# A change to a kernel

A Trainium2 kernel in Tile. Each change is traced through the code before it is run; then its result is given, and at the end why.

## The inputs

From the reference program:

~~~python
D_MODEL = 1024
BATCH = 1
SEQ = 256
DEPTH = 1
ATT_HEADS = 8
ATT_HEAD_DIM = 128
ATT_WIDTH = ATT_HEADS * ATT_HEAD_DIM
MOBA_BLOCK = 256
MOBA_TOPK = 3
Q_CHUNK = 128
ROPE_THETA = 500000.0
ROPE_DIM = ATT_HEAD_DIM // 4
GDN_HEADS = 8
GDN_KDIM = 128
GDN_VDIM = 128
GDN_KWIDTH = GDN_HEADS * GDN_KDIM
GDN_VWIDTH = GDN_HEADS * GDN_VDIM
CONV_WIDTH = 4
GDN_CHUNK = 64
EPS = 1e-6
NEG = -1e30
IN_SPLITS = [ATT_WIDTH, ATT_WIDTH, ATT_WIDTH, ATT_WIDTH,
             GDN_KWIDTH, GDN_KWIDTH, GDN_VWIDTH, GDN_VWIDTH,
             GDN_HEADS, GDN_HEADS,
             D_MODEL, D_MODEL]
IN_COLS = int(sum(IN_SPLITS))
IN_OFFSETS = [int(o) for o in np.cumsum(IN_SPLITS)[:-1]]
kernel_name = "moba_gdn_gated_hybrid_block"
_drawn_inputs = setup_inputs
def setup_inputs(seed: int = 0) -> dict:
    key = jax.random.key(seed)
    ks = jax.random.split(key, 12)
    conv_ch = 2 * GDN_KWIDTH + GDN_VWIDTH
    x = jax.random.normal(ks[0], (BATCH, SEQ, D_MODEL), jnp.float32)
    pre_norm_w = 1.0 + 0.05 * jax.random.normal(ks[1], (DEPTH, D_MODEL), jnp.float32)
    w_in = jax.random.normal(ks[2], (DEPTH, D_MODEL, IN_COLS), jnp.float32) * D_MODEL ** -0.5
    conv_w = jax.random.normal(ks[3], (DEPTH, CONV_WIDTH, conv_ch), jnp.float32) * CONV_WIDTH ** -0.5
    a_log = jnp.log(jax.random.uniform(ks[4], (DEPTH, GDN_HEADS), jnp.float32, 1.0, 16.0))
    dt = jnp.exp(jax.random.uniform(ks[5], (DEPTH, GDN_HEADS), jnp.float32,
                                    float(np.log(1e-3)), float(np.log(1e-1))))
    dt_bias = dt + jnp.log(-jnp.expm1(-dt))
    gdn_norm_w = 1.0 + 0.05 * jax.random.normal(ks[6], (DEPTH, GDN_VDIM), jnp.float32)
    w_branch_a = jax.random.normal(ks[7], (DEPTH, ATT_WIDTH, D_MODEL), jnp.float32) * ATT_WIDTH ** -0.5
    w_branch_b = jax.random.normal(ks[8], (DEPTH, GDN_VWIDTH, D_MODEL), jnp.float32) * GDN_VWIDTH ** -0.5
    w_out = jax.random.normal(ks[9], (DEPTH, D_MODEL, D_MODEL), jnp.float32) * D_MODEL ** -0.5
    post_norm_w = 1.0 + 0.05 * jax.random.normal(ks[10], (DEPTH, D_MODEL), jnp.float32)
    return {"x": x, "pre_norm_w": pre_norm_w, "w_in": w_in, "conv_w": conv_w,
            "a_log": a_log, "dt_bias": dt_bias, "gdn_norm_w": gdn_norm_w,
            "w_branch_a": w_branch_a, "w_branch_b": w_branch_b, "w_out": w_out,
            "post_norm_w": post_norm_w}
def setup_inputs(seed=0):
    import zlib
    import numpy as np
    out = dict(_drawn_inputs(seed))
    spreads = {}
    factors = {}
    for name, (base, spread) in spreads.items():
        noise = np.random.default_rng([zlib.crc32(name.encode()), seed]).standard_normal(out[name].shape)
        drawn = base * np.exp(spread * noise) if base else spread * noise
        out[name] = __import__('jax').numpy.asarray(drawn.astype(out[name].dtype))
    for name, factor in factors.items():
        out[name] = (out[name] * factor).astype(out[name].dtype)
    return out
~~~

## The kernel

This version passes the check below.

~~~python
from contextlib import ExitStack
import numpy as np
import concourse.bass as bass
import concourse.tile as tile
from concourse import mybir
from concourse._compat import with_exitstack
F32 = mybir.dt.float32
F32R = mybir.dt.float32r
I32 = mybir.dt.int32
AF = mybir.ActivationFunctionType
OP = mybir.AluOpType
P = 128
S = 256
D = 1024
H = 8
KT = D // P
NT = S // P
CW = 256
EPS = 1e-6
NEG = -1.0e30
ROPE_THETA = 500000.0
HALF = 16
QA, KA, VA, ZA, QB, KB, VB, ZB = [1024 * i for i in range(8)]
BD = 8192
GA = 8208
GB = 9232
@with_exitstack
def tile_moba_gdn_block(
    ctx: ExitStack,
    tc: tile.TileContext,
    x: bass.AP,
    pre_w: bass.AP,
    w_in: bass.AP,
    conv_w: bass.AP,
    a_log: bass.AP,
    dt_bias: bass.AP,
    gdn_w: bass.AP,
    w_a: bass.AP,
    w_b: bass.AP,
    w_out: bass.AP,
    post_w: bass.AP,
    c_sq: bass.AP,
    c_rope: bass.AP,
    out: bass.AP,
):
    nc = tc.nc
    clk = {"V": 0.0, "A": 0.0, "G": 0.0, "T": 0.0, "D": 0.0}
    cur = [0.0]
    frompe = [False]
    def run(e, cost, lat=0.16):
        s = max(clk[e], 0.0 if e == "T" and frompe[0] else cur[0])
        clk[e] = s + cost
        cur[0] = clk[e] + lat
        frompe[0] = e == "T"
    def at(t):
        cur[0] = t
        frompe[0] = False
    def size(ap):
        n = 1
        for d in ap.shape[1:]:
            n *= d
        return n
    def cost_v(op, n):
        if op in ("tensor_copy", "tensor_scalar"):
            return 0.13 + n / 1500.0
        if op == "reciprocal":
            return 0.07 + n * 0.0065
        return (0.13 if op == "scalar_tensor_tensor" else 0.07) + n / 960.0
    def cost_a(op, n):
        return 0.15 + n / 1200.0
    def cost_g(op, n):
        return 0.12 + n / 470.0 if op != "memset" else 0.1 + n / 1000.0
    class Eng:
        def __init__(self, e, eng, cost):
            self.e, self.eng, self.cost = e, eng, cost
        def __getattr__(self, op):
            fn = getattr(self.eng, op)
            def call(out, *a, **k):
                run(self.e, self.cost(op, size(out)))
                return fn(out, *a, **k)
            return call
    V = Eng("V", nc.vector, cost_v)
    A = Eng("A", nc.scalar, cost_a)
    G = Eng("G", nc.gpsimd, cost_g)
    class PE:
        def matmul(self, out, l, r, **k):
            one = l.dtype == F32R
            run("T", max(0.107, size(out) / 2350.0) if one else max(0.215, size(out) / 590.0), 0.25)
            nc.tensor.matmul(out, l, r, **k)
        def transpose(self, out, i, d):
            run("T", 0.11, 0.25)
            nc.tensor.transpose(out, i, d)
    T = PE()
    def dma(q, dst, src, after=False):
        if q is nc.gpsimd:
            run("G", 1.05, 0.0)
        s = max(clk["D"], cur[0])
        n = size(dst) * 4 * dst.shape[0]
        clk["D"] = s + n / 330000.0
        cur[0] = clk["D"] + 2.4
        q.dma_start(dst, src)
    cst = ctx.enter_context(tc.tile_pool(name="cst", bufs=1))
    big = ctx.enter_context(tc.tile_pool(name="big", bufs=9))
    dp = ctx.enter_context(tc.tile_pool(name="dp", bufs=24))
    wp = ctx.enter_context(tc.tile_pool(name="wp", bufs=4))
    tmp = ctx.enter_context(tc.tile_pool(name="tmp", bufs=2))
    psP = ctx.enter_context(tc.tile_pool(name="psP", bufs=3, space=bass.MemoryType.PSUM))
    psM = ctx.enter_context(tc.tile_pool(name="psM", bufs=5, space=bass.MemoryType.PSUM))
    dr = ctx.enter_context(tc.tile_pool(name="dr", bufs=1, space=bass.MemoryType.DRAM))
    ctx.enter_context(tc.manual_schedule())
    def bigt(name, dt=F32):
        return big.tile([P, 2048], dt, tag="big", name=name)
    def dt_(name, dt=F32):
        return dp.tile([P, 2, 256], dt, tag="d", name=name)
    def f(ap):
        return ap.bitcast(F32)
    def act(o, i, fn, **kw):
        A.activation(o, i, fn, **kw)
    tasks = []
    banks = [5]
    def tick():
        keep = cur[0], frompe[0]
        for e in list(tasks):
            if e[0] <= clk["T"]:
                step(e)
        cur[0], frompe[0] = keep
    def step(e):
        at(e[0])
        try:
            d = next(e[1])
            e[0] = clk["T"] + d if d else cur[0]
        except StopIteration:
            tasks.remove(e)
    def spawn(gen, first=True):
        keep = cur[0], frompe[0]
        e = [cur[0], gen]
        tasks.append(e)
        if first:
            step(e)
        cur[0], frompe[0] = keep
    def take(name):
        while banks[0] == 0:
            yield 0.3
        banks[0] -= 1
        return psM.tile([P, 512], F32, tag="m", name=name)
    def give():
        banks[0] += 1
    def until(cond):
        while not cond():
            yield 0.3
    flags = {}
    def done(k):
        flags[k] = cur[0]
    def need(*ks):
        while not all(k in flags for k in ks):
            yield 0.3
        t = max(flags[k] for k in ks)
        at(max(t, cur[0]))
        while clk["T"] < t:
            yield
    def drain(*ks):
        n = 0
        while not all(k in flags for k in ks):
            tick()
            clk["T"] += 0.2
            n += 1
            assert n < 5000, "stuck"
    xf = x.rearrange("b (t p) d -> p (b t) d", p=P)
    x0 = bigt("x0").rearrange("p (t d) -> p t d", t=NT)
    for t in range(NT):
        dma(nc.sync, x0[:, t, :], xf[:, t, :])
    sq = cst.tile([P, 768], F32, name="sq")
    dma(nc.scalar, sq[:, 0:128], c_sq[:, 0:128])
    par = cst.tile([P, 128], F32, name="par")
    G.memset(par, 0.0)
    dma(nc.scalar, par[97:105, :], pre_w.rearrange("o (k p) -> (o k) p", p=P))
    dma(nc.scalar, par[0:96, :], conv_w.rearrange("o w (b c) -> (o w b) c", c=P))
    dma(nc.scalar, par[96:97, :], gdn_w)
    dma(nc.gpsimd, sq[:, 128:768], c_sq[:, 128:768])
    ident = sq[:, 0:128]
    tri = sq[:, 128:256]
    mkl = sq[:, 256:384]
    mku = sq[:, 384:512]
    amask = sq[:, 512:768]
    rbd = cst.tile([P, KT, 16], F32, name="rbd")
    dma(nc.gpsimd, rbd, w_in.rearrange("(k p) c -> p k c", p=P)[:, :, BD:BD + 16])
    dtb = cst.tile([P, 2, 8], F32, name="dtb")
    dma(nc.gpsimd, dtb[:, 0, :], dt_bias.to_broadcast([P, H]))
    dma(nc.gpsimd, dtb[:, 1, :], a_log.to_broadcast([P, H]))
    ones = cst.tile([P, 2], F32, name="ones")
    G.memset(ones, 1.0)
    slots = []
    def add(kind, i, src, c0):
        slots.append((kind, i, src, c0))
    def pair(kind, o, n, src=w_in):
        for j in range(2):
            add(kind, 2 * n + j, src, o + (2 * n + j) * P)
    for n in range(4):
        pair("kb", KB, n)
        pair("qb", QB, n)
        pair("va", VA, n)
    for n in range(4):
        pair("qa", QA, n)
        pair("vb", VB, n)
        pair("zb", ZB, n)
    for k, o in (("ka", KA), ("za", ZA), ("ga", GA), ("gb", GB)):
        for n in range(4):
            pair(k, o, n)
    for n in range(8):
        add("wa", n, w_a, n * P)
        add("wb", n, w_b, n * P)
    for n in range(4):
        pair("wo", 0, n, w_out)
    NS = len(slots)
    LA = 3
    raws, wts, natw = {}, {}, {}
    def load(i):
        if i < NS:
            kind, n, src, c0 = slots[i]
            r = wp.tile([P, KT, P], F32, tag="raw", bufs=5, name=f"raw{i}")
            at(clk["T"])
            dma(nc.sync, r, src.rearrange("(k p) c -> p k c", p=P)[:, :, c0:c0 + P])
            raws[i] = r
            done(f"raw{i}")
    def prep(i):
        kind, n, src, c0 = slots[i]
        yield from need(f"raw{i}")
        r = raws.pop(i)
        if kind in ("va", "wo"):
            if n % 2 == 0:
                natw[kind, n // 2] = [bigt(f"{kind}{w}{n}", F32R).rearrange("p (k c) -> p k c", k=KT) for w in "hl"]
            c = slice((n % 2) * P, (n % 2) * P + P)
            hi, lo = (a[:, :, c] for a in natw[kind, n // 2])
        else:
            hi = wp.tile([P, KT, P], F32R, tag="hi", name=f"hi{i}")
            lo = wp.tile([P, KT, P], F32R, tag="lo", name=f"lo{i}")
            wts[i] = (hi, lo)
        act(hi, r, AF.Copy)
        yield
        if i < 48 and i % 3 == 2:
            G.tensor_tensor(lo, r, f(hi), op=OP.subtract)
        else:
            V.tensor_sub(lo, r, f(hi))
        done(f"w{i}")
        load(i + 5)
    def projT(i, rh, rl, name):
        hi, lo = wts.pop(i)
        ps = psP.tile([P, S], F32, tag="pj", name=name)
        c = 0
        for k in range(KT):
            for a, b in ((hi, rh), (hi, rl), (lo, rh)):
                T.matmul(ps, a[:, k, :], b(k), start=(c == 0), stop=(c == 3 * KT - 1))
                c += 1
                if c % 3 == 0 and c < 24:
                    tick()
        return ps
    def projN(lh, ll, t, wh, wl, name):
        ps = psP.tile([P, S], F32, tag="pj", name=name)
        c = 0
        for k in range(KT):
            for a, b in ((lh, wh), (ll, wh), (lh, wl)):
                T.matmul(ps, a(k)[:, t * P:(t + 1) * P], b[:, k, :], start=(c == 0), stop=(c == 3 * KT - 1))
                c += 1
                if c % 3 == 0 and c < 24:
                    tick()
        return ps
    def rsqrt(dst, src, n, name):
        a = tmp.tile([P, 2, 16], F32, tag="rsq", name=name)
        y, u = a[:, 0, :n], a[:, 1, :n]
        V.tensor_scalar(y.bitcast(I32), src.bitcast(I32), -0.5, float(0x5F3759DF), op0=OP.mult, op1=OP.add)
        for it in range(3):
            V.scalar_tensor_tensor(u, y, -0.5, y, op0=OP.mult, op1=OP.mult)
            V.tensor_mul(u, u, src)
            V.scalar_tensor_tensor(dst if it == 2 else y, u, 1.5, y, op0=OP.add, op1=OP.mult)
    for i in range(5):
        load(i)
    ss = cst.tile([P, 8], F32, name="ss")
    hn = bigt("hn").rearrange("p (t d) -> p t d", t=NT)
    act(hn[:, 0, :], x0[:, 0, :], AF.Square, accum_out=ss[:, 0:1])
    V.scalar_tensor_tensor(hn[:, 1, :], x0[:, 1, :], 1.0, x0[:, 1, :], op0=OP.mult, op1=OP.mult,
                           accum_out=ss[:, 1:2])
    V.tensor_scalar(ss[:, 2:4], ss[:, 0:2], 1.0 / D, EPS, op0=OP.mult, op1=OP.add)
    rsqrt(ss[:, 4:6], ss[:, 2:4], 2, "rx")
    banks[0] -= 1
    ps = psM.tile([P, 512], F32, tag="m", name="parT")
    T.transpose(ps[:, 0:128], par, ident)
    parT = cst.tile([P, 105], F32, name="parT")
    V.tensor_copy(parT, ps[:, 0:105])
    give()
    cw = parT[:, 0:96].rearrange("p (w b) -> p w b", w=4)
    gdnw = parT[:, 96:97]
    Hh = bigt("Hh", F32R).rearrange("p (k s) -> p k s", k=KT)
    Hl = bigt("Hl", F32R).rearrange("p (k s) -> p k s", k=KT)
    hh, hl = (lambda k: Hh[:, k, :]), (lambda k: Hl[:, k, :])
    for cq in range(4):
        c = slice(cq * 256, (cq + 1) * 256)
        V.tensor_scalar(hn[:, 0, c], x0[:, 0, c], ss[:, 4:5], None, op0=OP.mult)
        act(hn[:, 1, c], x0[:, 1, c], AF.Copy, scale=ss[:, 5:6])
        ps = psM.tile([P, 512], F32, tag="m", name=f"hT{cq}").rearrange("p (k s) -> p k s", k=2)
        for kk in range(2):
            for t in range(NT):
                k = cq * 2 + kk
                T.transpose(ps[:, kk, t * P:(t + 1) * P], hn[:, t, k * P:(k + 1) * P], ident)
        for kk in range(2):
            k = cq * 2 + kk
            pw_ = parT[:, 97 + k:98 + k]
            act(Hh[:, k, :], ps[:, kk, :], AF.Copy, scale=pw_)
            V.scalar_tensor_tensor(Hl[:, k, :], ps[:, kk, :], pw_, f(Hh[:, k, :]), op0=OP.mult, op1=OP.subtract)
    for i in range(LA):
        spawn(prep(i))
    sm = cst.tile([P, 20, 16], F32, name="sm")
    def sv(i):
        return sm[:, i, :].rearrange("p (t h) -> p t h", t=NT)
    (BETA, GG, GN, EG, EGL, K2, Q2, RK, RKB, CC, CE, T0, T1, T2, T3, F_, SSO, NCE) = range(18)
    Grow = bigt("Grow").rearrange("p (u s) -> p u s", u=16)
    def betadecay():
        hbd = cst.tile([P, KT, 16], F32R, name="hbd")
        lbd = cst.tile([P, KT, 16], F32R, name="lbd")
        act(hbd, rbd, AF.Copy)
        V.tensor_sub(lbd, rbd, f(hbd))
        yield
        psb = yield from take("psbd")
        i = 0
        for k in range(KT):
            for a, b in ((hbd, Hh), (hbd, Hl), (lbd, Hh)):
                T.matmul(psb[0:16, 0:S], a[:, k, :], b[:, k, :], start=(i == 0), stop=(i == 3 * KT - 1))
                i += 1
        bdT = cst.tile([16, S], F32, name="bdT")
        V.tensor_copy(bdT, psb[0:16, 0:S])
        yield
        for t in range(NT):
            T.transpose(psb[:, 256 + t * 16:256 + (t + 1) * 16], bdT[:, t * P:(t + 1) * P], ident[0:16, 0:16])
        bd = cst.tile([P, NT, 16], F32, name="bd")
        V.tensor_copy(bd, psb[:, 256:288])
        yield
        act(sv(BETA), bd[:, :, 0:8], AF.Exp, scale=-1.0)
        ea = cst.tile([P, 1, 8], F32, name="ea")
        act(ea[:, 0, :], dtb[:, 1, :], AF.Exp)
        V.tensor_tensor(sv(T0), bd[:, :, 8:16], dtb[:, 0:1, :].to_broadcast([P, NT, 8]), op=OP.add)
        V.tensor_scalar(sv(T1), sv(T0), 0.0, -1.0, op0=OP.max, op1=OP.mult)
        V.tensor_scalar(sv(T2), sv(T0), 0.0, None, op0=OP.min)
        V.tensor_tensor(sv(T2), sv(T2), sv(T1), op=OP.add)
        act(sv(T2), sv(T2), AF.Exp)
        yield
        V.tensor_scalar(sv(BETA), sv(BETA), 1.0, None, op0=OP.add)
        V.reciprocal(sv(BETA), sv(BETA))
        V.tensor_scalar(sv(T3), sv(T2), 2.0, None, op0=OP.add)
        V.reciprocal(sv(T0), sv(T3))
        V.tensor_mul(sv(T2), sv(T2), sv(T0))
        V.tensor_mul(sv(T3), sv(T2), sv(T2))
        V.tensor_scalar(sv(T0), sv(T3), 1.0 / 15.0, None, op0=OP.mult)
        for c in (13, 11, 9, 7, 5, 3):
            V.scalar_tensor_tensor(sv(T0), sv(T0), 1.0 / c, sv(T3), op0=OP.add, op1=OP.mult)
        V.scalar_tensor_tensor(sv(T0), sv(T0), 1.0, sv(T2), op0=OP.add, op1=OP.mult)
        V.scalar_tensor_tensor(sv(T1), sv(T0), -2.0, sv(T1), op0=OP.mult, op1=OP.add)
        V.tensor_tensor(sv(GG), sv(T1), ea.to_broadcast([P, NT, 8]), op=OP.mult)
        yield
        for t in range(NT):
            T.matmul(psb[:, 300 + t * 8:308 + t * 8], tri, sv(GG)[:, t, :], start=True, stop=True)
        V.tensor_copy(sm[:, GN, :], psb[:, 300:316])
        yield
        T.transpose(psb[0:16, 320:448], sm[:, GN, :], ident)
        gT = cst.tile([16, P], F32, name="gT")
        V.tensor_copy(gT, psb[0:16, 320:448])
        give()
        dg = dr.tile([16, P], F32, name="dg")
        dma(nc.gpsimd, dg, gT)
        dma(nc.gpsimd, Grow.rearrange("p u s -> p (u s)"),
                            dg.rearrange("u s -> (u s)").rearrange("(o n) -> o n", o=1).to_broadcast([P, 2048]))
        done("grow")
        act(sm[:, EG, :], sm[:, GN, :], AF.Exp)
        yield
        V.tensor_tensor(sm[:, EGL, :], Grow[:, :, 127], sm[:, GN, :], op=OP.subtract)
        yield
        act(sm[:, EGL, :], sm[:, EGL, :], AF.Exp)
    kq = [dt_(f"kq{h}").rearrange("p a (b s) -> p a b s", b=2) for h in range(H)]
    AV = [None] * H
    va = bigt("va").rearrange("p (t d) -> p t d", t=NT)
    Mall = bigt("Mall").rearrange("p (u s) -> p u s", u=16)
    Mv = Mall.rearrange("p (t h) s -> p t h s", t=NT)
    Gv = Grow.rearrange("p (t h) s -> p t h s", t=NT)
    def conv(ps, blk, dst, name, then=None):
        acc = tmp.tile([P, S], F32, tag="w1", bufs=10, name=f"acc{name}")
        th = tmp.tile([P, S], F32, tag="w1", bufs=10, name=f"th{name}")
        act(acc, ps, AF.Copy, scale=cw[:, 3, blk:blk + 1])
        for w in (2, 1, 0):
            sh = 3 - w
            V.scalar_tensor_tensor(acc[:, sh:], ps[:, :S - sh], cw[:, w, blk:blk + 1], acc[:, sh:],
                                   op0=OP.mult, op1=OP.add)
        yield
        act(th, acc, AF.Tanh, scale=0.5)
        yield
        V.scalar_tensor_tensor(dst, th.rearrange("p (t s) -> p t s", t=NT), 1.0,
                               acc.rearrange("p (t s) -> p t s", t=NT), op0=OP.add, op1=OP.mult)
        done(name)
        if then is not None:
            yield from then
    psq = psM.tile([P, 512], F32, tag="m", name="psq")
    def unit(h):
        yield from need("grow", f"k{h}", f"q{h}")
        us = slice(h, 16, 8)
        sqt = tmp.tile([P, 2, P], F32, tag="w1", bufs=10, name=f"sqt{h}")
        G.tensor_tensor(sqt, kq[h][:, :, 1, :], kq[h][:, :, 1, :], op=OP.mult)
        e = tmp.tile([P, 3, 2, P], F32, tag="E", bufs=2, name=f"E{h}")
        gb = sm[:, GN, us].unsqueeze(2).to_broadcast([P, 2, P])
        G.tensor_tensor(e[:, 2], Grow[:, us, :], gb, op=OP.subtract)
        G.tensor_tensor(e[:, 0:2], e[:, 2].unsqueeze(1).to_broadcast([P, 2, 2, P]),
                        sq[:, 256:512].rearrange("p (m s) -> p m s", m=2).unsqueeze(2).to_broadcast([P, 2, 2, P]),
                        op=OP.add)
        yield
        ps_ = yield from take(f"kk{h}")
        ps = ps_.rearrange("p (t s) -> p t s", t=NT)
        for t in range(NT):
            T.matmul(ps[:, t, :], kq[h][:, t, 0, :], kq[h][:, t, :, :], start=True, stop=True)
        yield
        AV[h] = dt_(f"AV{h}").rearrange("p a (t s) -> p a t s", t=NT)
        for t in range(NT):
            u = t * 8 + h
            V.scalar_tensor_tensor(Mall[:, u, :], ps[:, t, 0:128], 1.0, ident, op0=OP.mult, op1=OP.mult,
                                   accum_out=sm[:, K2, u:u + 1])
            T.matmul(psq[:, 2 * u:2 * u + 2], sqt[:, t, :], ones, start=True, stop=True)
        act(e[:, 0], e[:, 0], AF.Exp, scale=-1.0)
        act(e[:, 1], e[:, 1], AF.Exp)
        yield
        V.tensor_tensor(Mall[:, us, :], ps[:, :, 0:128], e[:, 0], op=OP.mult)
        V.tensor_tensor(AV[h][:, 0], ps[:, :, 128:256], e[:, 1], op=OP.mult)
        give()
        eg = tmp.tile([P, P], F32, tag="w1", bufs=10, name=f"eg{h}")
        act(eg, Grow[:, 8 + h, :], AF.Exp)
        G.tensor_tensor(kq[h][:, 1, 1, :], kq[h][:, 1, 1, :], eg, op=OP.mult)
        done(f"unit{h}")
    DT = [None]
    def inverses():
        yield from need(*[f"unit{h}" for h in range(H)])
        V.tensor_scalar(sm[:, T0, :], sm[:, K2, :], 4.0 * EPS, None, op0=OP.add)
        rsqrt(sm[:, RK, :], sm[:, T0, :], 16, "rk")
        V.tensor_mul(sm[:, RKB, :], sm[:, RK, :], sm[:, BETA, :])
        V.tensor_mul(sm[:, CC, :], sm[:, RK, :], sm[:, RKB, :])
        V.scalar_tensor_tensor(sm[:, NCE, :], sm[:, CC, :], -1.0, sm[:, EG, :], op0=OP.mult, op1=OP.mult)
        V.tensor_scalar(sm[:, RKB, :], sm[:, RKB, :], 0.5, None, op0=OP.mult)
        done("rkb")
        V.tensor_scalar(sm[:, Q2, :], psq[:, 0:32].rearrange("p (u o) -> p u o", o=2)[:, :, 0], EPS * 128.0,
                        EPS * 128.0 * 4.0 * EPS, op0=OP.mult, op1=OP.add)
        give()
        for u in range(16):
            V.tensor_scalar(Mall[:, u, :], Mall[:, u, :], sm[:, CC, u:u + 1], None, op0=OP.mult)
        dN = dr.tile([4, 16, 32, 32], F32, name="dN")
        for b in range(4):
            dma(nc.gpsimd, dN[b].rearrange("u i j -> i u j"), Mall[32 * b:32 * b + 32, :, 32 * b:32 * b + 32])
        NT_ = bigt("NtTt")
        Nt = NT_[:, 0:1024].rearrange("p (i j) -> p i j", i=32)
        Tt = NT_[:, 1024:1536].rearrange("p (c i) -> p c i", c=16)
        op = NT_[:, 1536:2048].rearrange("p (c i) -> p c i", c=16)
        dma(nc.gpsimd, Tt.rearrange("p c i -> p (c i)"), c_rope[:, 512:1024])
        for hf in range(2):
            dma(nc.gpsimd, Nt[64 * hf:64 * hf + 64].rearrange("p i j -> p (i j)"),
                                dN.rearrange("b u i j -> (b u) (i j)"))
        for b in range(4):
            G.memset(Mall[32 * b:32 * b + 32, :, 32 * b:32 * b + 32], 0.0)
        DT[0] = bigt("DT").rearrange("p (u s) -> p u s", u=16)
        G.memset(DT[0], 0.0)
        yield
        for j in range(31):
            n = 31 - j
            V.tensor_tensor(op[:, :, :n], Tt[:, :, j:j + 1].to_broadcast([P, 16, n]),
                            Nt[:, j + 1:32, j].unsqueeze(1).to_broadcast([P, 16, n]), op=OP.mult)
            V.tensor_tensor(Tt[:, :, j + 1:32], Tt[:, :, j + 1:32], op[:, :, :n], op=OP.subtract)
            yield
        dT = dr.tile([2, 4, 16, 16, 32], F32, name="dT")
        dma(nc.gpsimd, dT.rearrange("f b u c i -> (f b u) (c i)"), Tt.rearrange("p c i -> p (c i)"))
        for b in range(4):
            for hf in range(2):
                dma(nc.gpsimd, DT[0][32 * b + 16 * hf:32 * b + 16 * hf + 16, :, 32 * b:32 * b + 32],
                                    dT[hf, b].rearrange("u c i -> c u i"))
        yield
        done("dt")
    def vnat(h, v2):
        yield
        ps = yield from take(f"vT{h}")
        for t in range(NT):
            T.transpose(ps[:, t * P:(t + 1) * P], v2[:, t, :], ident)
        yield from need("rkb")
        yield
        for t in range(NT):
            u = t * 8 + h
            act(AV[h][:, 1, t, :], ps[:, t * P:(t + 1) * P], AF.Copy, scale=sm[:, RKB, u:u + 1])
        give()
        done(f"vs{h}")
    zs = [None] * H
    def zgate(dst, ps, name):
        th = tmp.tile([P, S], F32, tag="w1", bufs=10, name=f"thz{name}")
        act(th, ps, AF.Tanh, scale=0.5)
        yield
        V.scalar_tensor_tensor(dst, th, 1.0, ps, op0=OP.add, op1=OP.mult)
        done(f"z{name}")
    running = [0]
    def head(h):
        yield from need("dt", f"vs{h}")
        yield from until(lambda: running[0] < 3)
        running[0] += 1
        u0, u1 = h, 8 + h
        us = slice(h, 16, 8)
        Vs = AV[h][:, 1]
        AT = AV[h][:, 0]
        ps = yield from take(f"dl{h}")
        for t in range(NT):
            T.matmul(ps[:, t * P:(t + 1) * P], Mall[:, t * 8 + h, :], DT[0][:, t * 8 + h, :], start=True, stop=True)
        T.transpose(ps[:, 256:384], kq[h][:, 0, 0, :], ident)
        T.matmul(ps[:, 384:512], DT[0][:, u0, :], Vs[:, 0, :], start=True, stop=True)
        act(Mall[:, us, :], ps[:, 0:256].rearrange("p (t s) -> p t s", t=NT), AF.Copy)
        xz = tmp.tile([P, P], F32, tag="xz", bufs=4, name=f"xz{h}a")
        V.tensor_copy(xz, ps[:, 384:512])
        kd = tmp.tile([P, P], F32, tag="kd", bufs=3, name=f"kd{h}")
        act(kd, ps[:, 256:384], AF.Copy, scale=sm[:, EGL, u0:u0 + 1])
        yield
        def iters(u, xz, nm):
            xc = xz
            for it in range(3):
                T.matmul(ps[:, P * it:P * it + P], Mall[:, u, :], xc, start=True, stop=True)
                xn = tmp.tile([P, P], F32, tag="xn", bufs=6, name=f"xn{h}{nm}{it}")
                V.tensor_tensor(xn, xz, ps[:, P * it:P * it + P], op=OP.subtract)
                xc = xn
                yield
            return xc
        vn0 = yield from iters(u0, xz, "a")
        T.matmul(ps[:, 384:512], kd, vn0, start=True, stop=True)
        S1 = tmp.tile([P, P], F32, tag="S1", bufs=3, name=f"S1{h}")
        act(S1, ps[:, 384:512], AF.Copy)
        T.matmul(ps[:, 0:128], AT[:, 0, :], vn0, start=True, stop=True)
        jk = tmp.tile([P, P], F32, tag="w1", bufs=10, name=f"jk{h}")
        act(Vs[:, 0, :], ps[:, 0:128], AF.Copy)
        yield
        T.matmul(ps[:, 128:256], kq[h][:, 1, 0, :], S1, start=True, stop=True)
        V.scalar_tensor_tensor(Vs[:, 1, :], ps[:, 128:256], sm[:, NCE, u1:u1 + 1], Vs[:, 1, :],
                               op0=OP.mult, op1=OP.add)
        act(jk, Vs[:, 0, :], AF.Square, accum_out=sm[:, SSO, u0:u0 + 1])
        yield
        T.matmul(ps[:, 384:512], DT[0][:, u1, :], Vs[:, 1, :], start=True, stop=True)
        xz = tmp.tile([P, P], F32, tag="xz", bufs=4, name=f"xz{h}b")
        V.tensor_copy(xz, ps[:, 384:512])
        yield
        vn1 = yield from iters(u1, xz, "b")
        T.matmul(ps[:, 384:512], kq[h][:, 1, 1, :], S1, start=True, stop=False)
        T.matmul(ps[:, 384:512], AT[:, 1, :], vn1, start=False, stop=True)
        act(Vs[:, 1, :], ps[:, 384:512], AF.Copy)
        give()
        running[0] -= 1
        yield
        act(jk, Vs[:, 1, :], AF.Square, accum_out=sm[:, SSO, u1:u1 + 1])
        done(f"o{h}")
    yb = [None] * H
    ya = [None] * H
    def hilo(y, src):
        act(y[:, 0, :], src, AF.Copy)
        G.tensor_tensor(y[:, 1, :], src, f(y[:, 0, :]), op=OP.subtract)
    def ybtask():
        yield from need(*[f"o{h}" for h in range(H)])
        V.scalar_tensor_tensor(sm[:, T0, :], sm[:, SSO, :], 1.0 / 128.0, sm[:, Q2, :], op0=OP.mult, op1=OP.add)
        rsqrt(sm[:, F_, :], sm[:, T0, :], 16, "rf")
        V.tensor_scalar(sm[:, F_, :], sm[:, F_, :], 0.5, None, op0=OP.mult)
        yield
        for h in range(H):
            ps = yield from take(f"oT{h}")
            Vs = AV[h][:, 1]
            for t in range(NT):
                u = t * 8 + h
                V.tensor_scalar(Vs[:, t, :], Vs[:, t, :], sm[:, F_, u:u + 1], None, op0=OP.mult)
            yield
            for t in range(NT):
                T.transpose(ps[:, t * P:(t + 1) * P], Vs[:, t, :], ident)
            y = tmp.tile([P, S], F32, tag="w1", bufs=10, name=f"yb_{h}")
            V.scalar_tensor_tensor(y, ps[:, 0:S], gdnw, zs[h][:, 0, :], op0=OP.mult, op1=OP.mult)
            give()
            yb[h] = dt_(f"yb{h}", F32R)
            hilo(yb[h], y)
            yield
        done("yb")
    qa = [None]
    ka = [None]
    def ropetask():
        yield from need(*[f"qa{h}" for h in range(H)], *[f"ka{h}" for h in range(H)])
        rope = cst.tile([P, 2, S], F32, name="rope")
        dma(nc.gpsimd, rope.rearrange("p a s -> p (a s)"), c_rope[:, 0:512])
        dq = dr.tile([2, 8, 32, S], F32, name="dq")
        dq2 = dr.tile([2, 8, 32, S], F32, name="dq2")
        rt_ = bigt("rt").rearrange("p (i w s) -> p i w s", i=4, w=2)
        rt = [rt_[:, i] for i in range(4)]
        for w, a in enumerate((qa[0], ka[0])):
            dma(nc.gpsimd, dq[w].rearrange("h r s -> r h s"), a[0:32, :, :])
        for w in range(2):
            for a in range(2):
                dma(nc.gpsimd, rt[a][:, w, :], dq[w, :, 16 * a:16 * a + 16, :])
        yield
        cosb = rope[:, 0:1, :].to_broadcast([P, 2, S])
        sinb = rope[:, 1:2, :].to_broadcast([P, 2, S])
        G.tensor_tensor(rt[2], rt[0], cosb, op=OP.mult)
        G.tensor_tensor(rt[3], rt[1], sinb, op=OP.mult)
        G.tensor_tensor(rt[2], rt[2], rt[3], op=OP.subtract)
        G.tensor_tensor(rt[3], rt[0], sinb, op=OP.mult)
        G.tensor_tensor(rt[0], rt[1], cosb, op=OP.mult)
        G.tensor_tensor(rt[3], rt[3], rt[0], op=OP.add)
        for w in range(2):
            for a in range(2):
                dma(nc.gpsimd, dq2[w, :, 16 * a:16 * a + 16, :], rt[2 + a][:, w, :])
        for w, a in enumerate((qa[0], ka[0])):
            dma(nc.gpsimd, a[0:32, :, :], dq2[w].rearrange("h r s -> r h s"))
        yield
        done("rope")
    SC = 128.0 ** -0.5
    arun = [0]
    def att(h):
        yield from need("rope", f"za{h}")
        yield from until(lambda: arun[0] < 2)
        arun[0] += 1
        q, k = qa[0][:, h, :], ka[0][:, h, :]
        ps = yield from take(f"s{h}")
        T.matmul(ps[:, 0:128], q[:, 0:128], k[:, 0:128], start=True, stop=True)
        T.matmul(ps[:, 128:384], q[:, 128:256], k, start=True, stop=True)
        pp = tmp.tile([P, 768], F32, tag="E", bufs=2, name=f"p{h}")
        p = pp[:, 0:384]
        mx = tmp.tile([P, 8], F32, tag="mx", name=f"mx{h}")
        ab = ((0, 128), (128, 384))
        for t, (a, b) in enumerate(ab):
            V.tensor_tensor_reduce(p[:, a:b], ps[:, a:b], amask[:, 256 - (b - a):256], 1.0, NEG, op0=OP.add, op1=OP.max,
                                   accum_out=mx[:, t:t + 1])
        V.tensor_scalar(mx[:, 2:4], mx[:, 0:2], -SC, None, op0=OP.mult)
        yield
        for t, (a, b) in enumerate(ab):
            act(p[:, a:b], p[:, a:b], AF.Exp, scale=SC, bias=mx[:, 2 + t:3 + t], accum_out=mx[:, 4 + t:5 + t])
        yield
        V.reciprocal(mx[:, 6:8], mx[:, 4:6])
        for t, (a, b) in enumerate(ab):
            V.tensor_scalar(p[:, a:b], p[:, a:b], mx[:, 6 + t:7 + t], None, op0=OP.mult)
        yield
        for i in range(3):
            T.transpose(ps[:, i * P:(i + 1) * P], p[:, i * P:(i + 1) * P], ident)
        pe = pp[:, 384:768]
        act(pe, ps[:, 0:384], AF.Copy)
        yield
        hs = slice(h * P, (h + 1) * P)
        T.matmul(ps[:, 0:256], va[:, 0, hs], pe[:, 0:256], start=True, stop=False)
        T.matmul(ps[:, 128:256], va[:, 1, hs], pe[:, 256:384], start=False, stop=True)
        y = tmp.tile([P, S], F32, tag="w1", bufs=10, name=f"ya_{h}")
        V.scalar_tensor_tensor(y, ps[:, 0:256], 0.5, zs[h][:, 1, :], op0=OP.mult, op1=OP.mult)
        give()
        ya[h] = dt_(f"ya{h}", F32R)
        hilo(ya[h], y)
        arun[0] -= 1
        done(f"ya{h}")
    tg = [None] * KT
    mt = {}
    mHL = [None, None]
    def merge(n, pa, pb):
        m, y = pa, pb
        yield
    def outn(n, t, ps):
        yield
    spawn(betadecay())
    for h in range(H):
        spawn(unit(h), False)
    spawn(inverses(), False)
    for h in range(H):
        spawn(head(h), False)
    spawn(ybtask(), False)
    spawn(ropetask(), False)
    for h in range(H):
        spawn(att(h), False)
    xr = pwt = None
    ob = None
    fo = cst.tile([P, 2, 16], F32, name="fo")
    of = out.rearrange("b (t p) d -> p (b t) d", p=P)
    def final(t, n, ps):
        c = slice(n * 256, n * 256 + 256)
        jk = tmp.tile([P, S], F32, tag="w1", bufs=10, name=f"jo{t}{n}")
        act(jk, ps, AF.Square, accum_out=fo[:, t, n:n + 1])
        V.tensor_tensor(ob[:, t, c], ps, pwt[:, c], op=OP.mult)
        if n == 3:
            V.tensor_reduce(fo[:, t, 4:5], fo[:, t, 0:4], axis=mybir.AxisListType.X, op=OP.add)
            V.tensor_scalar(fo[:, t, 5:6], fo[:, t, 4:5], 1.0 / D, 4.0 * EPS, op0=OP.mult, op1=OP.add)
            rsqrt(fo[:, t, 6:7], fo[:, t, 5:6], 1, f"ro{t}")
            for q in range(2):
                c = slice(q * 512, q * 512 + 512)
                V.scalar_tensor_tensor(ob[:, t, c], ob[:, t, c], fo[:, t, 6:7], xr[:, t, c], op0=OP.mult, op1=OP.add)
                dma(nc.sync if q == 0 else nc.scalar, of[:, t, c], ob[:, t, c])
    for i, (kind, n, src, c0) in enumerate(slots):
        if i + LA < NS:
            spawn(prep(i + LA))
        drain(f"w{i}")
        at(flags[f"w{i}"])
        if kind == "wa" and n == 0:
            drain("yb", *[f"ya{h}" for h in range(H)])
        if kind in ("kb", "qb", "vb"):
            ps = projT(i, hh, hl, f"p{kind}{n}")
            if kind == "kb":
                spawn(conv(ps, 8 + n, kq[n][:, :, 0, :], f"k{n}"))
            elif kind == "qb":
                spawn(conv(ps, n, kq[n][:, :, 1, :], f"q{n}"))
            else:
                v2 = tmp.tile([P, NT, P], F32, tag="w1", bufs=10, name=f"v2{n}")
                spawn(conv(ps, 16 + n, v2, f"v{n}", vnat(n, v2)))
        elif kind in ("zb", "za"):
            w = 0 if kind == "zb" else 1
            ps = projT(i, hh, hl, f"p{kind}{n}")
            if w == 0:
                zs[n] = dt_(f"zs{n}")
            spawn(zgate(zs[n][:, w, :], ps, kind[1] + str(n)))
        elif kind in ("qa", "ka"):
            dst = qa if kind == "qa" else ka
            if n == 0:
                dst[0] = bigt(kind).rearrange("p (k s) -> p k s", k=KT)
            ps = projT(i, hh, hl, f"p{kind}{n}")
            act(dst[0][:, n, :], ps, AF.Copy)
            done(f"{kind}{n}")
        elif kind == "va":
            if n % 2 == 1:
                wh, wl = natw.pop((kind, n // 2))
                for t in range(NT):
                    ps = projN(hh, hl, t, wh, wl, f"pva{n}{t}")
                    act(va[:, t, (n // 2) * 256:(n // 2) * 256 + 256], ps, AF.Copy)
                    if t == 0:
                        tick()
        elif kind in ("ga", "gb"):
            w = 0 if kind == "ga" else 1
            if w == 0:
                tg[n] = dt_(f"tg{n}")
            ps = projT(i, hh, hl, f"p{kind}{n}")
            act(tg[n][:, w, :], ps, AF.Tanh, scale=0.5)
        elif kind == "wa":
            ps = projT(i, lambda k: ya[k][:, 0, :], lambda k: ya[k][:, 1, :], f"pwa{n}")
            m = tmp.tile([P, S], F32, tag="w1", bufs=10, name=f"m{n}")
            V.scalar_tensor_tensor(m, tg[n][:, 0, :], 1.0, ps, op0=OP.add, op1=OP.mult)
        elif kind == "wb":
            ps = projT(i, lambda k: yb[k][:, 0, :], lambda k: yb[k][:, 1, :], f"pwb{n}")
            y = tmp.tile([P, S], F32, tag="w1", bufs=10, name=f"my{n}")
            V.scalar_tensor_tensor(y, tg[n][:, 1, :], 1.0, ps, op0=OP.add, op1=OP.mult)
            G.tensor_tensor(y, y, m, op=OP.add)
            if n == 0:
                mH = bigt("mH", F32R).rearrange("p (k s) -> p k s", k=KT)
                mL = bigt("mL", F32R).rearrange("p (k s) -> p k s", k=KT)
                xr = bigt("xr").rearrange("p (t d) -> p t d", t=NT)
                dma(nc.gpsimd, xr, xf)
                pwt = bigt("pwt")[:, 0:D]
                dma(nc.gpsimd, pwt, post_w.to_broadcast([P, D]))
            act(mH[:, n, :], y, AF.Copy)
            V.tensor_sub(mL[:, n, :], y, f(mH[:, n, :]))
        elif kind == "wo":
            mh, ml = (lambda k: mH[:, k, :]), (lambda k: mL[:, k, :])
            if n == 1:
                ob = bigt("ob").rearrange("p (t d) -> p t d", t=NT)
            todo = {1: [(0, 0), (1, 0)], 3: [(0, 1), (1, 1)], 5: [], 7: [(0, 2), (0, 3), (1, 2), (1, 3)]}.get(n, [])
            for t, c in todo:
                wh, wl = natw["wo", c]
                ps = projN(mh, ml, t, wh, wl, f"po{t}{c}")
                final(t, c, ps)
                tick()
        tick()
_INS = ["x", "pre_norm_w", "w_in", "conv_w", "a_log", "dt_bias", "gdn_norm_w", "w_branch_a", "w_branch_b", "w_out",
        "post_norm_w"]
_FLAT = {"w_in": (D, 10256), "w_branch_a": (D, D), "w_branch_b": (D, D), "w_out": (D, D)}
_OUTS = [((1, S, D), "float32")]
def _constants():
    i = np.arange(P)
    sq = np.zeros((P, 896), np.float32)
    sq[:, 0:128] = np.eye(P)
    sq[:, 128:256] = i[:, None] <= i[None, :]
    sq[:, 256:384] = np.where(i[:, None] > i[None, :], 0.0, 1e30)
    sq[:, 384:512] = np.where(i[:, None] <= i[None, :], 0.0, -1e30)
    sq[:, 640:768] = np.where(i[:, None] >= i[None, :], 0.0, NEG)
    rope = np.zeros((P, 1024), np.float32)
    inv = np.power(np.float32(ROPE_THETA), -np.arange(HALF, dtype=np.float32) * np.float32(2.0 / 32))
    ang = np.arange(S, dtype=np.float32)[None, :] * inv.astype(np.float32)[i % HALF][:, None]
    rope[:, 0:256] = np.cos(ang)
    rope[:, 256:512] = np.sin(ang)
    tt = np.zeros((P, 16, 32), np.float32)
    for p in range(P):
        for c in range(16):
            tt[p, c, 16 * (p // 64) + c] = 1.0
    rope[:, 512:1024] = tt.reshape(P, 512)
    return {"c_sq": sq, "c_rope": rope}
def kernel(**inputs):
    import concourse.bacc as _bacc
    from concourse.bass_utils import run_bass_kernel_spmd as _run
    nc = _bacc.Bacc("TRN2", target_bir_lowering=False, num_devices=1)
    arrays, args = {}, []
    vals = {}
    for name in _INS:
        a = np.ascontiguousarray(inputs[name])
        if name in _FLAT:
            a = a.reshape(_FLAT[name])
        vals[name] = a
    vals.update(_constants())
    for name, a in vals.items():
        arrays[f"in_{name}_dram"] = a
        args.append(nc.dram_tensor(f"in_{name}_dram", a.shape, mybir.dt.from_np(a.dtype), kind="ExternalInput").ap())
    for i, (shape, dtype) in enumerate(_OUTS):
        dt = mybir.dt.from_np(np.dtype(dtype))
        args.append(nc.dram_tensor(f"out_{i}_dram", shape, dt, kind="ExternalOutput").ap())
    with tile.TileContext(nc) as tc:
        tile_moba_gdn_block(tc, *args)
    r = _run(nc, [arrays], core_ids=[0])
    return r.results[0]["out_0_dram"]
~~~

## The check

Each version is built for the chip and then run in the instruction-level simulator with its race detector on. The run must end, and the outputs must be finite and agree with the reference within bounds. A version can fail by a data race, a semaphore race, a deadlock, NaN or inf, wrong values, a read of memory that it has not written, or a refusal by the build. The simulator fills memory that was never written with NaN and refuses most reads of bytes that still belong to an earlier tile. Tile gives a tile its slot at its first write; tiles of one tag take their slots in the order in which the code first writes them, while other ready work may be reordered; a deadlock over slots is found when the kernel is built.

## Change 1, to the kernel above

~~~diff
--- before.py
+++ after.py
@@ -47,14 +47,17 @@
     clk = {"V": 0.0, "A": 0.0, "G": 0.0, "T": 0.0, "D": 0.0}
     cur = [0.0]
     frompe = [False]
+    dbase = [None]
     def run(e, cost, lat=0.16):
         s = max(clk[e], 0.0 if e == "T" and frompe[0] else cur[0])
         clk[e] = s + cost
         cur[0] = clk[e] + lat
         frompe[0] = e == "T"
+        dbase[0] = None
     def at(t):
         cur[0] = t
         frompe[0] = False
+        dbase[0] = None
     def size(ap):
         n = 1
         for d in ap.shape[1:]:
@@ -91,13 +94,16 @@
             run("T", 0.11, 0.25)
             nc.tensor.transpose(out, i, d)
     T = PE()
-    def dma(q, dst, src, after=False):
+    def dma(q, dst, src):
+        base = cur[0] if dbase[0] is None else dbase[0]
         if q is nc.gpsimd:
-            run("G", 1.05, 0.0)
-        s = max(clk["D"], cur[0])
-        n = size(dst) * 4 * dst.shape[0]
-        clk["D"] = s + n / 330000.0
-        cur[0] = clk["D"] + 2.4
+            clk["G"] = max(clk["G"], base) + 1.05
+        n = size(dst) * 4 * dst.shape[0] / 330000.0
+        clk["D"] = max(clk["D"], clk["T"])
+        end = max(clk["D"], base) + n
+        clk["D"] += n
+        at(max(end + 2.4, cur[0]))
+        dbase[0] = base
         q.dma_start(dst, src)
     cst = ctx.enter_context(tc.tile_pool(name="cst", bufs=1))
     big = ctx.enter_context(tc.tile_pool(name="big", bufs=9))
@@ -167,16 +173,15 @@
             assert n < 5000, "stuck"
     xf = x.rearrange("b (t p) d -> p (b t) d", p=P)
     x0 = bigt("x0").rearrange("p (t d) -> p t d", t=NT)
-    for t in range(NT):
-        dma(nc.sync, x0[:, t, :], xf[:, t, :])
+    dma(nc.sync, x0[:, 0, :], xf[:, 0, :])
+    dma(nc.scalar, x0[:, 1, :], xf[:, 1, :])
     sq = cst.tile([P, 768], F32, name="sq")
-    dma(nc.scalar, sq[:, 0:128], c_sq[:, 0:128])
+    dma(nc.sync, sq[:, 0:128], c_sq[:, 0:128])
     par = cst.tile([P, 128], F32, name="par")
     G.memset(par, 0.0)
-    dma(nc.scalar, par[97:105, :], pre_w.rearrange("o (k p) -> (o k) p", p=P))
-    dma(nc.scalar, par[0:96, :], conv_w.rearrange("o w (b c) -> (o w b) c", c=P))
-    dma(nc.scalar, par[96:97, :], gdn_w)
-    dma(nc.gpsimd, sq[:, 128:768], c_sq[:, 128:768])
+    dma(nc.sync, par[97:105, :], pre_w.rearrange("o (k p) -> (o k) p", p=P))
+    dma(nc.gpsimd, par[0:96, :], conv_w.rearrange("o w (b c) -> (o w b) c", c=P))
+    dma(nc.gpsimd, par[96:97, :], gdn_w)
     ident = sq[:, 0:128]
     tri = sq[:, 128:256]
     mkl = sq[:, 256:384]
@@ -187,6 +192,7 @@
     dtb = cst.tile([P, 2, 8], F32, name="dtb")
     dma(nc.gpsimd, dtb[:, 0, :], dt_bias.to_broadcast([P, H]))
     dma(nc.gpsimd, dtb[:, 1, :], a_log.to_broadcast([P, H]))
+    dma(nc.gpsimd, sq[:, 128:768], c_sq[:, 128:768])
     ones = cst.tile([P, 2], F32, name="ones")
     G.memset(ones, 1.0)
     slots = []
~~~

### Trace

1. Hunks in order.
- H1: adds `dbase = [None]`, reset in `run` and `at`. Python state of the cost model only.
- H2: `dma` drops the unused `after` argument and gets a new clock model: `base` kept across consecutive DMAs, `clk["D"]` advanced by `n` only, `clk["G"]` set without `run`. This sets `cur[0]`, hence `flags`, `e[0]` and the emission order of all tasks, so it reaches tags big (9), d (24), raw (5), hi/lo (4), w1 (10), E (2), m (5), pj (3).
- H3: `x0[:, 1, :]` to scalar, `sq[:, 0:128]` and `par[97:105]` to sync, `par[0:96]` and `par[96:97]` to gpsimd.
- H4: the load of `sq[:, 128:768]` moves after the `dtb` loads.

2. Queue legality. Every moved DMA is a plain fp32 to fp32 copy with no transpose, cast or accumulate. The Trainium skill, "DMA: Bandwidth & Descriptors", ties only those three features to one generator. `par[0:96]` is 96 rows of 512 B, `par[96:97]` one row: 97 runs in all, small. No call passes `after=`, so the signature holds.

3. `par`: `G.memset(par, 0.0)` is followed on the same engine by two gpsimd DMAs into it, and by a sync DMA into rows 97..104. Is the write-after-write ordered? Queue order would not do it, but all are tracked accesses to one pool tile outside any critical section, and Tile emits the semaphores. Rows 0..95, 96 and 97..104 are disjoint; rows 105..127 hold the memset's zeros for `T.transpose(ps[:, 0:128], par, ident)`. `sq[:, 128:768]` is still emitted in the prologue, ahead of the first read, `tri` in `betadecay`. Closed.

4. The new clock, prologue. At 330000 B/µs each `x0` half (524288 B) costs 1.59. `clk["D"]`: 1.59, 3.18, `sq` 0.2 gives 3.38, then `par`, `rbd`, `dtb` about 0.4, `sq` rest 0.99, near 4.8. `load(0..4)` each call `at(clk["T"])` with 0, so the ends are about 6.4, 8.0, 9.5, 11.1, 12.7, flags 2.4 later. Before, each DMA started at `cur[0]` of the previous one, with 2.4 (plus 1.05 on gpsimd) added each time, so `clk["D"]` reached roughly 30 before the loads. All these flags fall earlier.

5. Chains of DMAs shrink most. In `inverses` the 7 DMAs (`dN` 4, `Tt` 1, `Nt` 2) cost about 7 × 3.5 before and now about 7 × 1.05 on `clk["G"]`; the 9 DMAs before `done("dt")` cost about 31 before and about 4 now. The 6 + 6 DMAs of `ropetask` shrink likewise. The old model also pushed `clk["D"]` to those late times, which delayed every `raw` flag. So `dt`, `grow` and `rope` are flagged tens of modelled µs earlier, and `head`, `ybtask` and `att` are emitted several slots earlier (a slot is 24 × 0.109 = 2.6).

6. Can `drain` assert "stuck"? Each trip adds 0.2 to `clk["T"]`, 1000 in all; flags are smaller than before, and `need` only waits on presence and time. `banks` is a counter restored by `give()`. It ends.

7. Reads not guarded by a flag: can earlier emission put a read ahead of its writer?
- `unit` needs `grow`, set before `EG` and `EGL` are written. `inverses` reads `EG` after all 8 units; `k7`, `q7` come from slots 19 and 21. `betadecay` starts before slot 0 and has two yields left after `grow`, so it finishes long before.
- `head` needs `dt` and `vs{h}`; `vnat` needs `rkb`, which needs every unit, so `AV[h]` exists. `NCE` precedes `done("rkb")`.
- `ybtask` reads `zs[h][:, 0, :]` needing only `o0..o7`. `o7` needs `vs7` from vb7, slot 45. zb6, zb7 are slots 46, 47. After `vs7`, `head(7)` still has about 10 yields, each with PE, V and A latencies near 1 µs, then `rsqrt`, then 7 heads of 2 yields before `zs[7]` is read: well over 20 µs against two slots plus `zgate`, about 7. `zs[0..5]` come from slots 28 to 41. The margin does not rest on when `dt` is flagged.
- `att` needs `rope` and `za{h}`; `va` was completed at slot 23.
- `tg`, `ya`, `yb` are covered by main-loop order and `drain("yb", ...)`.

8. Tag big, 9 slots, under the new order. Early: x0, hn, Hh, Hl, Grow, va, Mall, plus `vah`/`val`. `prep(4)` is spawned at i = 1, after x0 and hn have had all their accesses emitted. Slots 4..23: Hh, Hl, Grow, va, Mall and va weight pairs; pair n+1 is first written at `prep(6n+10)`, spawned at i = 6n+7, after pair n's `projN` at i = 6n+5: 5 + 2 = 7, up to 9 with a late release. At slot 24: Hh, Hl, va, Mall, qa, NtTt, DT, Grow dying with unit 7, last va pair dying at slot 23: 8 to 10 names, but the dying ones have all accesses emitted, since `inverses` needs all units and its bigs follow a long chain. At slot 48: Hh, Hl, va, qa, ka, Mall, DT, NtTt at most 8; `rt` near slot 56 makes 9 at worst. Earlier `dt` and heads free NtTt, Mall, DT sooner, so the peak falls.

9. Tag d, 24 slots. kq 8 + AV 8 + zs 8 = 24 at slot 47. yb tiles come after all heads: kq dead, AV[h] dead just before yb[h], so 8 zs + 8 = 16. tg starts at slot 64, ya after `rope`. If no head had finished at slot 64, `tg0` would need a kq slot whose release is emitted later; the earlier `dt` moves the heads away from that limit. Later: zs 8 + yb 8 + tg 8 = 24, and ya[h] replaces zs[h] once `ybtask` and `att(h)` have read it. The y of `att(h)` reads `zs[h][:, 1, :]` before `ya[h]` is written, so a slot frees if `ybtask` is past h, which earlier heads favour.

10. Tags w1 (10), E (2), m (5). `v2{n}` stays live until `vnat` transposes it, after `take`. `vnat` holds a bank until `rkb`: psq holds 1, so 4 remain. Could vnats starve unit 7? vb0 is slot 26, unit 7 takes its bank after slot 21 and `grow`, now earlier. Closed. With 3 heads holding banks, 2 remain for vnat. E: units 0..7 each start on `grow`; an earlier `grow` means fewer queued at once than before, easing the 2 slots. In `att`, `arun[0] < 2` matches E and mx bufs, and xz 4, kd 3, S1 3, xn 6 match `running[0] < 3`, whatever the timing. The exact interleaving of w1 cannot be simulated on paper; its lifetimes are a few yields against 10 slots.

11. Dependent DMAs now modelled as parallel (`dg` then `Grow`, `dN` then `Nt`, `dq` then `rt`): emission order within a generator is unchanged and the DRAM tiles are pool tiles of `dr`, so Tile's waits remain.

12. Weighing. No arithmetic, shape or allocation changes. The possible faults are, first, a slot deadlock at build from the new emission order (d at exactly 24, big at 9), which steps 8 to 10 show easing, and second, `ybtask` reading `zs[7]`, which rests only on step 7's margin in modelled time after `vs7`. The riskiest new access is the gpsimd DMA into `par[0:96]` behind `G.memset(par, 0.0)`, closed by Tile's tracking of the `cst` tile. A pass is expected.

Verdict before the run: it passes the check (chance of passing: 80 in 100).

### Result

The version deadlocked.

~~~text
DeadlockException: Deadlock detected!
Tile raw78_3680 (needed by I-3681, InstDMACopy from kernel.py::107) is waiting for a slot of tag 'raw' of pool 'wp' (bufs=5); all of that tag's slots are held by raw73_3435, raw74_3533, raw75_3572, raw76_3600, raw77_3643.
Tile tg5_3605 (needed by I-3651, InstActivation from kernel.py::83) is waiting for a slot of tag 'd' of pool 'dp' (bufs=24); all of that tag's slots are held by AV4_1034, AV5_1089, AV6_1293, AV7_1343, tg0_3365, tg1_3408, tg2_3463, tg3_3499, tg4_3560, ya0_3113, ya1_3150, ya2_3246, ya3_3253, ya4_3423, ya5_3543, ya6_3617, yb0_3444, yb1_3529, yb2_3627, zs3_1814, zs4_2011, zs5_2055, zs6_2251, zs7_2295.
If the tiles on a line above must be live at the same time, raise bufs= for their tag or give some of them another tag.
  line 804, in kernel: with tile.TileContext(nc) as tc:
~~~

## Trying a fix

tg5's write waits for tag d: 4 AV, 5 tg, 7 ya, 3 yb and 5 zs make 24. The raw78 line likely follows, its holders' copies standing behind that activation. AV[h] frees at yb[h], and zs[h] only once att(h) and ybtask have both read it. With kq dead, a ya's and b yb's, AV, zs, ya and yb take 16 + max(0, a - b): here 20, and tg5 is the 25th. Step 9 took ya[h] as replacing zs[h], but att needs only rope and za, so it ran ahead. The new `dma` clock flags rope sooner. A repair must hold ya behind yb, and release kq before tg fills the remaining 8 slots. Flagging each yb[h] for att, and draining o{n} before tg[n], supplies both without altering the DMA changes.

~~~diff
--- before.py
+++ after.py
@@ -580,4 +580,5 @@
             yb[h] = dt_(f"yb{h}", F32R)
             hilo(yb[h], y)
+            done(f"yb{h}")
             yield
         done("yb")
@@ -616,5 +617,5 @@
     arun = [0]
     def att(h):
-        yield from need("rope", f"za{h}")
+        yield from need("rope", f"za{h}", f"yb{h}")
         yield from until(lambda: arun[0] < 2)
         arun[0] += 1
@@ -729,4 +730,5 @@
             w = 0 if kind == "ga" else 1
             if w == 0:
+                drain(f"o{n}")
                 tg[n] = dt_(f"tg{n}")
             ps = projT(i, hh, hl, f"p{kind}{n}")
~~~

With a at most b, AV, zs, ya and yb take 16 slots of tag d. Before tg[n], heads 0 to n are finished, so at most 7 - n kq tiles remain beside n + 1 tg tiles: 24 at most. Attention moves later, toward the drain before wa, where banks and tag E keep their counters. The risk is a hidden fault in tag big or w1 under the new order; the tg5 wait itself should be gone. Chance of passing: 80 in 100.

The patched version passed the check.

The pass confirms that the three edits together suffice; neither gate was tested alone, and the patched version was not run on a chip. They cure the fault for the check. "here 20" should be 19, as AV3 is already released, so `tg5` is the 25th. "must hold ya behind yb" is too strict: a lead that fits the free slots would do. The `att` gate gives up early overlap of attention with the heads. `ybtask` still names no `zb` flag.

## Why change 1 failed

The deciding rules are the check's, that tiles of one tag get their slots at first write, in code order, and that of the kernel's `tc.manual_schedule()`, under which an instruction that waits for a slot holds up everything written after it on its engine. Tag `d` has 24 slots, and in the failing version no line counts them or ties the order of `ya` to that of `yb`.

The new `dma` clock changes only the emission order here. The same allocations passed before on timing alone: the old clock serialised `ropetask`'s 13 DMAs, which likely held `att` back.

On a chip. The build stops while the instructions are being ordered, so no program exists and nothing reaches a chip.

The trace in hindsight. Step 9 went wrong: "ya[h] replaces zs[h]", "which earlier heads favour". It assumed that `ybtask` leads `att` without testing the reverse, although `att` needs only `"rope", f"za{h}"`, `ybtask` needs all eight heads, and step 5 had itself moved `rope` earlier. With 24 of 24 slots at `tg7`, a lead of one head by `att` already counts 25 until the next `AV` tile is released, and `dt_` has no guard like `take`. Step 12 ranked this deadlock first, then dismissed it as "easing".

Step 5's "6 + 6 DMAs of `ropetask`" is 7 + 6.

The second fault that step 12 names, the read of `zs[7]` in `ybtask` with no flag for it, is not the one reported. The message names `zs7_2295` and `yb0_3444`, so `zs[7]` was allocated well before `ybtask` reached its first `yb` tile. The patched version adds no flag for it and passed, so it did not arise in that order either.

To carry over. When a change to an emission-order cost model shifts generator tasks that allocate from one tag with no slot counter, count the tag's live tiles for every relative order that the `need` flags allow. A total that exceeds `bufs` in any of those orders is a possible slot deadlock at build, even if the order that ran before fits.
